# A change to a kernel

A Trainium2 kernel in Tile. Each change is traced through the code before it is run; then its result is given, and at the end why.

## The inputs

From the reference program:

~~~python
D_MODEL = 1024
BATCH = 1
SEQ = 2048
DEPTH = 2
DEC_BATCH = 1
DEC_SEQ = 32
PAST_LEN = 2048
CHUNK = 64
N_MIXERS = 2
N_LAYERS_A = (DEPTH + 1) // 2
N_LAYERS_B = DEPTH // 2
EPS = 1e-6
NEG_INF = -1e30
A_HEADS = 16
A_HEAD_DIM = D_MODEL // A_HEADS
A_BAND_CHUNKS = 8
A_WINDOW = A_BAND_CHUNKS * CHUNK
REL_CLIP = 128
B_HEADS = 16
B_NOPE = 64
B_ROPE = 32
B_VDIM = 64
KV_LORA = 256
Q_LORA = 384
B_IN = Q_LORA + KV_LORA + B_ROPE + B_HEADS * B_VDIM
ROPE_THETA = 10000.0
Q_BLOCK = 128
kernel_name = "hybrid_streaming_band_mla_step"
_drawn_inputs = setup_inputs
def setup_inputs(seed: int = 0) -> dict:
    key = jax.random.key(seed)
    ks = jax.random.split(key, 32)
    f32 = jnp.float32
    def nrm(k, shape, s):
        return jax.random.normal(k, shape, f32) * s
    def gain(k, shape):
        return 1.0 + 0.02 * jax.random.normal(k, shape, f32)
    a_cache = min(A_WINDOW, PAST_LEN)
    D = D_MODEL
    return {
        "x_prompt": nrm(ks[0], (BATCH, SEQ, D), 1.0),
        "x_sample": nrm(ks[1], (DEC_BATCH, DEC_SEQ, D), 1.0),
        "cache_a_k": nrm(ks[2], (N_LAYERS_A, DEC_BATCH, a_cache, A_HEADS, A_HEAD_DIM), 1.0),
        "cache_a_v": nrm(ks[3], (N_LAYERS_A, DEC_BATCH, a_cache, A_HEADS, A_HEAD_DIM), 1.0),
        "cache_mla_ckv": nrm(ks[4], (N_LAYERS_B, DEC_BATCH, PAST_LEN, KV_LORA), 1.0),
        "cache_mla_krope": nrm(ks[5], (N_LAYERS_B, DEC_BATCH, PAST_LEN, B_ROPE), 1.0),
        "c_prompt": nrm(ks[6], (BATCH, D), 1.0),
        "c_sample": nrm(ks[7], (DEC_BATCH, D), 1.0),
        "norm_g": gain(ks[8], (DEPTH, D)),
        "ada_w": nrm(ks[9], (DEPTH, D, 3 * D), 0.5 * D ** -0.5),
        "ada_b": nrm(ks[10], (DEPTH, 3 * D), 0.02),
        "a_w_in": nrm(ks[11], (N_LAYERS_A, D, 4 * D), D ** -0.5),
        "a_g_q": gain(ks[12], (N_LAYERS_A, A_HEAD_DIM)),
        "a_g_k": gain(ks[13], (N_LAYERS_A, A_HEAD_DIM)),
        "a_rel_bias": nrm(ks[14], (N_LAYERS_A, A_HEADS, 2 * REL_CLIP + 1), 0.5),
        "a_w_out": nrm(ks[15], (N_LAYERS_A, D, D), D ** -0.5),
        "b_w_in": nrm(ks[16], (N_LAYERS_B, D, B_IN), D ** -0.5),
        "b_g_cq": gain(ks[17], (N_LAYERS_B, Q_LORA)),
        "b_w_uq": nrm(ks[18], (N_LAYERS_B, Q_LORA, B_HEADS * (B_NOPE + B_ROPE)), Q_LORA ** -0.5),
        "b_g_ckv": gain(ks[19], (N_LAYERS_B, KV_LORA)),
        "b_w_ukv": nrm(ks[20], (N_LAYERS_B, KV_LORA, B_HEADS * (B_NOPE + B_VDIM)), KV_LORA ** -0.5),
        "b_g_qn": gain(ks[21], (N_LAYERS_B, B_NOPE)),
        "b_g_qr": gain(ks[22], (N_LAYERS_B, B_ROPE)),
        "b_g_kn": gain(ks[23], (N_LAYERS_B, B_NOPE)),
        "b_g_kr": gain(ks[24], (N_LAYERS_B, B_ROPE)),
        "b_w_out": nrm(ks[25], (N_LAYERS_B, B_HEADS * B_VDIM, D), (B_HEADS * B_VDIM) ** -0.5),
    }
def setup_inputs(seed=0):
    import zlib
    import numpy as np
    out = dict(_drawn_inputs(seed))
    spreads = {}
    factors = {'cache_a_k': 5.51,
     'cache_a_v': 4.396,
     'cache_mla_ckv': 8.0,
     'cache_mla_krope': 8.0,
     'norm_g': 2.888,
     'a_g_q': 8.0,
     'a_g_k': 2.762,
     'a_rel_bias': 8.0,
     'b_g_cq': 8.0,
     'b_w_uq': 3.88,
     'b_g_ckv': 2.862,
     'b_g_qn': 8.0,
     'b_g_qr': 8.0,
     'b_g_kn': 8.0}
    for name, (base, spread) in spreads.items():
        noise = np.random.default_rng([zlib.crc32(name.encode()), seed]).standard_normal(out[name].shape)
        drawn = base * np.exp(spread * noise) if base else spread * noise
        out[name] = __import__('jax').numpy.asarray(drawn.astype(out[name].dtype))
    for name, factor in factors.items():
        out[name] = (out[name] * factor).astype(out[name].dtype)
    return out
~~~

## The kernel

This version passes the check below. Parts that the changes do not touch are left out, as marked.

~~~python
from contextlib import ExitStack
import concourse.bass as bass
import concourse.tile as tile
from concourse import mybir
from concourse.masks import make_identity
from concourse._compat import with_exitstack
F32 = mybir.dt.float32
F32R = mybir.dt.float32r
AF = mybir.ActivationFunctionType
ALU = mybir.AluOpType
AX = mybir.AxisListType
PSUM = bass.MemoryType.PSUM
DRAM = bass.MemoryType.DRAM
D = 1024
SEQ = 2048
NS = 32
KT = D // 128
EPS = 1e-6
NEG = -1e30
AH = 16
NBLK = SEQ // 512
ASCALE = 64 ** -0.5
BSCALE = 96 ** -0.5
EXT = 1024
def f32(ap):
    return ap if ap.dtype == F32 else ap.bitcast(F32)
def f32r(ap):
    return ap.bitcast(F32R)
def flip(t, c0, c1):
    n = t.shape[1]
    a = t[:, n - c1:n - c0]
    return bass.AP(a.tensor, a.offset + c1 - c0 - 1, [list(a.ap[0]), [-1, c1 - c0]])
@with_exitstack
def trunk(ctx: ExitStack, tc: tile.TileContext, I, O, stop=99):
    nc = tc.nc
    V, S, G, T = nc.vector, nc.scalar, nc.gpsimd, nc.tensor
    def dma(dst, src, eng=nc.sync):
        eng.dma_start(f32(dst), f32(src))
    const = ctx.enter_context(tc.tile_pool(name="const", bufs=1))
# ... lines 40 to 53 stand in the diff
    ones = const.tile([128, 64], F32, name="ones")
    V.memset(ones, 1.0)
    half_ones = const.tile([128, 2, 128], F32R, name="half_ones")
    V.memset(f32(half_ones), 0.0)
    V.tensor_copy(half_ones[:, 0, 0:64], ones[:, 0:64])
    V.tensor_copy(half_ones[:, 1, 64:128], ones[:, 0:64])
    def slot():
        return wp.tile([128, 2, 512], F32R, tag="w", name="w")
    def split(hi, lo, src, hi_eng=S):
        if hi_eng is S:
            S.copy(hi, src)
        else:
            hi_eng.tensor_copy(hi, src)
        G.tensor_tensor(lo, src, f32(hi), ALU.subtract)
    def wpair(srcs, alloc=None, stage=None):
        raw = f32((stage or slot)())
        out = []
        for i, src in enumerate(srcs):
            n = src.shape[-1] if len(src.shape) == 2 else src.shape[1] * src.shape[2]
            dst = raw[:, i, 0:n]
            dma(dst if len(src.shape) == 2 else dst.rearrange("p (a b) -> p a b", b=src.shape[2]), src)
            w = (alloc or slot)()
            split(w[:, 0, 0:n], w[:, 1, 0:n], dst)
            out.append(w)
        return out
    def rstd(ssq, n, inv, rows=128):
        ms = small.tile([128, 16], F32, tag="ms", name="ms")[:rows, :n]
        if isinstance(inv, float):
            V.tensor_scalar(ms, ssq, inv, EPS, ALU.mult, ALU.add)
        else:
            V.tensor_tensor(ms, ssq, inv, ALU.mult)
            V.tensor_scalar(ms, ms, EPS, None, ALU.add)
        y = small.tile([128, 16], F32, tag="rs", name="rs")[:rows, :n]
        t = small.tile([128, 16], F32, tag="rt", name="rt")[:rows, :n]
        S.activation(t, ms, AF.Ln)
        S.activation(y, t, AF.Exp, scale=-0.5)
        V.tensor_tensor(t, y, y, ALU.mult)
        V.scalar_tensor_tensor(t, t, -0.5, ms, ALU.mult, ALU.mult)
        V.scalar_tensor_tensor(y, t, 1.5, y, ALU.add, ALU.mult)
        return y
    def mm3(out, lhs, rhs, start, stop):
        T.matmul(out, lhs[0], rhs[0], start=start, stop=False)
        T.matmul(out, lhs[0], rhs[1], start=False, stop=False)
        T.matmul(out, lhs[1], rhs[0], start=False, stop=stop)
    def bank(tag):
        return psum["pool"].tile([128, 512], F32, tag=tag, name=tag, bufs=psum["bufs"][tag])
    cT = const.tile([128, KT, 2], F32, name="cT")
    dma(cT[:, :, 0], I["c_prompt"].rearrange("o (k p) -> p (o k)", p=128))
    dma(cT[:, :, 1], I["c_sample"].rearrange("o (k p) -> p (o k)", p=128))
    e = small.tile([128, 16], F32, tag="ms", name="e")
    cf = cT.rearrange("p k c -> p (k c)")
    S.activation(e, cf, AF.Exp, scale=-1.0)
    V.tensor_scalar(e, e, 1.0, None, ALU.add)
# ... lines 107 to 110 left out
    def ada(i):
        gn = const.tile([128, KT], F32, name=f"gn{i}")
        dma(gn, I["norm_g"][i].rearrange("(k p) -> p k", p=128))
        gc = const.tile([128, KT, 2], F32, name=f"gc{i}")
        sc = const.tile([128, KT, 2], F32, name=f"sc{i}")
        tmp = f32(slot())
        adab, modr = tmp[0:2, 0, :], tmp[0:2, 1, :]
        for pair in range(3):
            acc = [bank("mm") for _ in range(2)]
            for k in range(KT):
                w = f32(slot()).rearrange("p a b -> p (a b)")
                dma(w, I["ada_w"][i, 128 * k:128 * k + 128, 1024 * pair:1024 * pair + 1024])
                for n in range(2):
                    T.matmul(acc[n][0:2, :], cT[:, k, :], w[:, 512 * n:512 * n + 512],
                             start=(k == 0), stop=(k == KT - 1))
            for n in range(2):
                c0 = 1024 * pair + 512 * n
                dma(adab, bass.AP(I["ada_b"].tensor, I["ada_b"].offset + i * 3 * D + c0,
                                           [[0, 2], [1, 512]]))
                V.tensor_tensor(modr, acc[n][0:2, :], adab, ALU.add)
# ... lines 131 to 134 left out
                for q in range(4):
                    T.transpose(tp[:, 2 * q:2 * q + 2], modr[:, 128 * q:128 * q + 128], ident[0:2, 0:2])
                src = tp[:, 0:8].rearrange("p (k c) -> p k c", c=2)
                ks = slice(4 * n, 4 * n + 4)
                if pair == 0:
                    V.tensor_copy(sc[:, ks, :], src)
                else:
                    V.scalar_tensor_tensor(gc[:, ks, :], src, 1.0,
                                           gn[:, ks].unsqueeze(2).broadcast_to([128, 4, 2]),
                                           ALU.add, ALU.mult)
        gcol.append(gc)
        scol.append(sc)
    def xnorm(x, rows=128):
        sq = small.tile([128, 2], F32, tag="sq", name="sq")
        for n in range(2):
            junk = bank("tp")
            S.activation(junk[:rows, :], x[:, 512 * n:512 * n + 512], AF.Square, accum_out=sq[:rows, n:n + 1])
        s1 = small.tile([128, 1], F32, tag="s1", name="s1")
# ... lines 153 to 161 stand in the diff
            S.activation(h, tp, AF.Identity, bias=scol[layer][:, k, 0:1], scale=gcol[layer][:, k, 0:1])
            split(dst[k][:, 0, :], dst[k][:, 1, :], h, V)
    def to_hsT(xs, layer, dst):
        tp = bank("tp")
        for k in range(KT):
            T.transpose(tp[:, 32 * k:32 * k + 32], xs[:, 128 * k:128 * k + 128], ident[0:32, 0:32])
        h = small.tile([128, KT, 32], F32, tag="hs32", name="hs32", bufs=1)
        src = tp[:, 0:256].rearrange("p (k t) -> p k t", t=32)
        V.tensor_tensor(h, src, gcol[layer][:, :, 1:2].broadcast_to([128, KT, 32]), ALU.mult)
        V.tensor_tensor(h, h, scol[layer][:, :, 1:2].broadcast_to([128, KT, 32]), ALU.add)
        split(dst[:, :, 0:32], dst[:, :, 32:64], h, V)
    ada(0)
    actx = ExitStack()
    at = actx.enter_context(tc.tile_pool(name="at", bufs=2))
    def at1(shape, name, dt=F32, bufs=1):
        return at.tile(shape, dt, tag=name, name=name, bufs=bufs)
    rext_d = dram.tile([AH, EXT], F32, name="rext")
    ext_d = dram.tile([AH, EXT], F32, name="ext")
    rb = wp.tile([128, 2, 512], F32R, tag="w", name="rb")
    rbf = f32(rb).rearrange("p a b -> p (a b)")[0:AH, :]
    rr = wp.tile([128, 2, 512], F32R, tag="w", name="rr")
    rrf = f32(rr).rearrange("p a b -> p (a b)")[0:AH, :]
    V.memset(rbf, 0.0)
    dma(rbf[:, 0:257], I["a_rel_bias"][0])
    V.tensor_copy(rbf[:, 257:EXT], rbf[:, 256:257].broadcast_to([AH, EXT - 257]))
    rev = bass.AP(rbf.tensor, rbf.offset + EXT - 1, [list(rbf.ap[0]), [-1, EXT]])
    V.tensor_copy(rrf, rev)
    dma(ext_d, rbf)
    dma(rext_d, rrf)
    gq = const.tile([128, 1], F32, name="gq")
    gk = const.tile([128, 1], F32, name="gk")
    gkr = const.tile([128, 2, 64], F32, name="gkr")
    for h in range(2):
        dma(gq[64 * h:64 * h + 64, :], I["a_g_q"][0].rearrange("(p o) -> p o", o=1))
        dma(gk[64 * h:64 * h + 64, :], I["a_g_k"][0].rearrange("(p o) -> p o", o=1))
        dma(gkr[:, h, :], bass.AP(I["a_g_k"].tensor, I["a_g_k"].offset, [[0, 128], [1, 64]]))
    V.tensor_scalar(gq, gq, ASCALE, None, ALU.mult)
    zs_d = dram.tile([4, NS, D], F32, name="zs")
    oz_d = dram.tile([8, 128, SEQ], F32, name="oz")
    ca_d = dram.tile([8, 2, 128, 512], F32R, name="carry_k")
    cv_d = dram.tile([8, 128, 1024], F32R, name="carry_v")
    xs = f32(slot()).rearrange("p a b -> p (a b)")[0:NS, :]
    hsT = at1([128, KT, 64], "hsT", F32R)
    dma(xs, I["x_sample"][0])
    xnorm(xs, NS)
    to_hsT(xs, 0, hsT)
    KA = [[at1([128, 512], f"KA{h}{b}", F32R) for b in range(2)] for h in range(2)]
    KG = [[at1([65, 512], f"KG{h}{b}", F32R) for b in range(2)] for h in range(2)]
    for h in range(2):
        for b in range(2):
            V.tensor_scalar(KG[h][b][64:65, :].rearrange("o (a c) -> o a c", c=64),
                            ones[64:65, :].unsqueeze(1).broadcast_to([1, 8, 64]), -1.0, None, ALU.mult)
# ... lines 214 to 357 stand in the diff
        for b in range(2):
            blk = 2 * half + b
            xn = []
            for j in range(4):
                x = f32(slot()).rearrange("p a b -> p (a b)")
                dma(x, xsrc[512 * blk + 128 * j:512 * blk + 128 * j + 128, :])
# ... lines 364 to 370 stand in the diff
            for k in range(0, KT, 2):
                W += wpair([I["a_w_in"][0, 128 * i:128 * i + 128, :].rearrange("p (s c) -> p s c", s=4)
# ... lines 373 to 387 stand in the diff
                for k in range(KT):
                    for n in range(2):
                        T.matmul(p[0:64, :], hsT[:, k, :], W[k][:, n, :],
                                 start=(k == 0 and n == 0), stop=(k == KT - 1 and n == 1))
                zt = at1([NS, 512], "o")
                S.copy(zt, p[32:64, :])
                V.tensor_tensor(zt, p[0:32, :], zt, ALU.add)
                dma(zs_d[:, :, 128 * g:128 * g + 128].rearrange("s t c -> t s c"),
                             zt.rearrange("t (s c) -> t s c", s=4))
                vt = None
            else:
                vt = at1([128, 4, 256], "VT", F32R, 3)
# ... lines 400 to 408 stand in the diff
    if stop <= 1:
        dma(O["dbg"].rearrange("(a b) c -> a b c", a=8), oz_d)
        pctx.close()
        wctx.close()
        return
    sctx = ExitStack()
    sp = sctx.enter_context(tc.tile_pool(name="sp", bufs=1))
    def row(n=NS):
        return f32(slot()).rearrange("p a b -> p (a b)")[0:n, :]
    def sums(src, n, d, rows=NS):
        q = sp.tile([NS, 1024], F32, tag="sqs", name="sqs")[:rows, 0:n * d]
        S.activation(q, src, AF.Square)
        s = small.tile([NS, 16], F32, tag="sss", name="sss")[:rows, 0:n]
        V.tensor_reduce(s, q.rearrange("p (h d) -> p h d", d=d), AX.X, ALU.add)
        return s
    def block_diag(dst, qT, gcl):
        V.memset(f32(dst), 0.0)
        for p2 in range(2):
            for e in range(2):
                rs = slice(64 * e, 64 * e + 64)
                cs = slice(64 * p2 + 32 * e, 64 * p2 + 32 * e + 32)
                src = qT[rs, 0:256].rearrange("p (q r t) -> p q r t", r=2, t=32)[:, :, p2, :]
                hi, lo = dst[rs, :, p2, 0, cs], dst[rs, :, p2, 1, cs]
                S.activation(hi, src, AF.Copy, scale=gcl[rs, 0:1])
                V.scalar_tensor_tensor(lo, src, gcl[rs, 0:1], f32(hi), ALU.mult, ALU.subtract)
# ... lines 434 to 439 left out
    def transposed_p(P, n_keys, PT):
        nt = (n_keys + 127) // 128
        for i0 in range(0, nt, 4):
            b = bank("tp")
            n = min(4, nt - i0)
            for i in range(n):
                c0 = 128 * (i0 + i)
                kk = min(128, n_keys - c0)
                T.transpose(b[0:kk, 128 * i:128 * i + 128], P[:, c0:c0 + kk], ident)
            kk = 128 if n > 1 else min(128, n_keys - 128 * i0)
            assert (n_keys - 128 * i0) >= 128 * n or n == 1
            cs = slice(128 * i0, 128 * (i0 + n))
            S.copy(PT[0:kk, 0, cs], b[0:kk, 0:128 * n])
            V.tensor_tensor(PT[0:kk, 1, cs], b[0:kk, 0:128 * n], f32(PT[0:kk, 0, cs]), ALU.subtract)
    def softmax_rows(sc, n):
        m = small.tile([128, 1], F32, tag="smx", name="smx")
        V.tensor_reduce(m, sc, AX.X, ALU.max)
        V.tensor_scalar(m, m, -1.0, None, ALU.mult)
        l = small.tile([128, 1], F32, tag="sml", name="sml")
        S.activation(sc, sc, AF.Exp, bias=m, accum_out=l)
        V.reciprocal(l, l)
        return l
    def diag_out(o, r, dst, quad):
        for i in range(4):
            c0 = 256 * quad + 64 * i
            S.activation(dst[:, c0:c0 + 64], o[32 * i:32 * i + 32, 64 * i:64 * i + 64], AF.Copy,
                         scale=r[32 * i:32 * i + 32, 0:1])
    def gated_T(o, z, dst):
        e = row()
        S.activation(e, z, AF.Exp, scale=-1.0)
        V.tensor_scalar(e, e, 1.0, None, ALU.add)
# ... lines 471 to 473 left out
        rows_T(o, KT, dst)
    def rows_T(x, nk, dst):
        tp = bank("tp")
        for k in range(nk):
            T.transpose(tp[:, 32 * k:32 * k + 32], x[:, 128 * k:128 * k + 128], ident[0:32, 0:32])
        src = tp[:, 0:32 * nk].rearrange("p (k t) -> p k t", t=32)
        S.copy(dst[:, :, 0:32], src)
        V.tensor_tensor(dst[:, :, 32:64], src, f32(dst[:, :, 0:32]), ALU.subtract)
    def s_proj(lhsT, nk, rhs, n, dst):
        p = bank("mm")
# ... lines 484 to 487 left out
        S.copy(dst, p[32:64, 0:n])
        V.tensor_tensor(dst, p[0:32, 0:n], dst, ALU.add)
# ... lines 490 to 492 left out
    dma(O["av_s"], sv_)
    gkrow = gkr[0:NS, 0:1, :].broadcast_to([NS, 16, 64])
    for t in (sq_, sk_):
        r = rstd(sums(t, 16, 64), 16, 1.0 / 64, NS)
        V.tensor_tensor(t.rearrange("p (h d) -> p h d", d=64), t.rearrange("p (h d) -> p h d", d=64),
                        r.unsqueeze(2).broadcast_to([NS, 16, 64]), ALU.mult)
    BD = sp.tile([128, 4, 2, 2, 128], F32R, name="BD")
    tp = bank("tp")
    for p2 in range(8):
        T.transpose(tp[:, 32 * p2:32 * p2 + 32], sq_[:, 128 * p2:128 * p2 + 128], ident[0:32, 0:32])
    block_diag(BD, tp, gq)
    V.tensor_tensor(sk_.rearrange("p (h d) -> p h d", d=64), sk_.rearrange("p (h d) -> p h d", d=64), gkrow, ALU.mult)
    dma(O["ak_s"], sk_)
    kn = sp.tile([128, KT, 64], F32R, name="kn")
    rows_T(sk_, KT, kn)
    vn = slot(), slot()
    for n in range(2):
        S.copy(vn[n][0:NS, 0, :], sv_[:, 512 * n:512 * n + 512])
        V.tensor_tensor(vn[n][0:NS, 1, :], sv_[:, 512 * n:512 * n + 512], f32(vn[n][0:NS, 0, :]), ALU.subtract)
    os_ = row()
    for quad in range(4):
        qc = slice(256 * quad, 256 * quad + 256)
        kc = f32(slot()).rearrange("p a b -> p (a b)").rearrange("p (t c) -> p t c", c=256)
        dma(kc, I["cache_a_k"][0, 0].rearrange("(t p) h d -> p t (h d)", p=128)[:, :, qc])
        vsrc = I["cache_a_v"][0, 0].rearrange("(t p) h d -> p t (h d)", p=128)
        vs = wpair([vsrc[:, 2 * n:2 * n + 2, qc] for n in range(2)])
        bs = sp.tile([128, 544], F32, tag="bs", name="bs", bufs=2)
        for i in range(4):
            dma(bs[32 * i:32 * i + 32, :], bass.AP(ext_d.tensor, ext_d.offset + (4 * quad + i) * EXT + 97,
                                                   [[1, 32], [1, 544]]))
        s0, s1 = bank("st"), bank("st")
        for p2 in range(2):
            tp = bank("tp")
            for t in range(4):
                T.transpose(tp[:, 128 * t:128 * t + 128], kc[:, t, 128 * p2:128 * p2 + 128], ident)
            kp = slot()
            S.copy(kp[:, 0, :], tp)
            V.tensor_tensor(kp[:, 1, :], tp, f32(kp[:, 0, :]), ALU.subtract)
            knp = kn[:, 2 * quad + p2, :]
            mm3(s0, (BD[:, quad, p2, 0, :], BD[:, quad, p2, 1, :]), (kp[:, 0, :], kp[:, 1, :]), p2 == 0, p2 == 1)
# ... lines 533 to 535 left out
        V.tensor_tensor(sc[:, 0:512], s0, flip(bs, 0, 512), ALU.add)
        V.tensor_tensor(sc[:, 512:544], s1[:, 0:NS], flip(bs, 512, 544), ALU.add)
# ... lines 538 to 540 left out
        o = bank("av")
        vals = [(vs[t // 2][:, 0, 256 * (t % 2):256 * (t % 2) + 256], vs[t // 2][:, 1, 256 * (t % 2):256 * (t % 2) + 256])
                for t in range(4)]
        c0 = 256 * (quad % 2)
        vals.append((vn[quad // 2][0:NS, 0, c0:c0 + 256], vn[quad // 2][0:NS, 1, c0:c0 + 256]))
        pv_blocks(o[:, 0:256], PT, vals, 544)
        diag_out(o, r, os_, quad)
    ozsT = slot()[:, 0, :].rearrange("p (k t) -> p k t", t=64)
    gated_T(os_, sz_, ozsT)
    if stop <= 2:
        dma(O["dbg"][0:NS, 0:1024], os_)
    sctx.close()
    pctx.close()
    if stop <= 2:
        wctx.close()
        return
    pctx = psum_pool(mm=3, tp=3)
    ada(1)
    x1_d = dram.tile([SEQ, D], F32, name="x1")
    h1_d = dram.tile([16, 128, KT * 256], F32R, name="h1")
    sz_d = dram.tile([KT, 128, SEQ], F32, name="sz")
    cctx = ExitStack()
    cp = cctx.enter_context(tc.tile_pool(name="cp", bufs=1))
    def ct(shape, name, dt=F32, bufs=1):
        return cp.tile(shape, dt, tag=name, name=name, bufs=bufs)
    def cslot():
        return cp.tile([128, 2, 512], F32R, tag="cw", name="cw", bufs=14)
    def gate_tile(i, c, n):
        g = ct([128, D], "gate") if c == 0 else ct([128, D], "x", bufs=5)
        dma(g[0:n, :], bass.AP(gate_d[i].tensor, gate_d[i].offset + c * D, [[0, n], [1, D]]))
        return g
    def out_sample(W, gates, xs_src, dst):
        for n in range(2):
            t = ct([128, 512], "ot", bufs=2)[0:NS, :]
            s_proj(ozsT, KT, lambda k, hl: W[2 * k + n][:, hl, :], 512, t)
            cs = slice(512 * n, 512 * n + 512)
            V.tensor_tensor(t, t, gates[0:NS, cs], ALU.mult)
            V.tensor_tensor(dst[:, cs], xs_src[:, cs], t, ALU.add)
    gp, gs = gate_tile(0, 0, 128), gate_tile(0, 1, NS)
    def wrows(w_dram, k, c0, alloc=None, stage=None):
        return wpair([w_dram[128 * k:128 * k + 128, c0 + 512 * n:c0 + 512 * n + 512] for n in range(2)], alloc, stage)
    W = []
    for k in range(KT):
        W += wrows(I["a_w_out"][0], k, 0)
    xs1 = ct([128, D], "x", bufs=5)[0:NS, :]
    dma(xs1, I["x_sample"][0])
    out_sample(W, gs, xs1, xs1)
    WZ = []
    for k in range(KT):
        WZ += wrows(I["b_w_in"][0], k, 672, slot if k < 5 else cslot)
    hsn = ct([128, D], "x", bufs=5)[0:NS, :]
    V.tensor_copy(hsn, xs1)
    xnorm(hsn, NS)
    hs1T = ct([128, KT, 64], "hs1T", F32R)
    to_hsT(hsn, 1, hs1T)
    zs1 = ct([128, D], "x", bufs=5)[0:NS, :]
    for n in range(2):
        s_proj(hs1T, KT, lambda k, hl: WZ[2 * k + n][:, hl, :], 512, zs1[:, 512 * n:512 * n + 512])
    xs1_d = dram.tile([NS, D], F32, name="xs1_d")
    zs1_d = dram.tile([NS, D], F32, name="zs1_d")
    hs1_d = dram.tile([128, KT * 64], F32R, name="hs1_d")
    dma(xs1_d, xs1)
    dma(zs1_d, zs1)
    dma(hs1_d, hs1T.rearrange("p k t -> p (k t)"))
    def out_tile(W, ozt, n, xt, gp):
        p = bank("mm")
        cs = slice(512 * n, 512 * n + 512)
        for k in range(KT):
            oz = ozt[k // 4]
            ks = slice(128 * (k % 4), 128 * (k % 4) + 128)
            mm3(p, (oz[:, 0, ks], oz[:, 1, ks]), (W[2 * k + n][:, 0, :], W[2 * k + n][:, 1, :]), k == 0, k == KT - 1)
        t = ct([128, 512], "ot", bufs=2)
        V.tensor_tensor(t, p, gp[:, cs], ALU.mult)
        V.tensor_tensor(xt[:, cs], xt[:, cs], t, ALU.add)
    def oz_tile(src_d, tok, alloc, stage=None):
        return wpair([src_d[4 * a:4 * a + 4, :, tok:tok + 128].rearrange("g p t -> p g t") for a in range(2)],
                     alloc, stage)
    def xstage():
        return ct([128, D], "x", bufs=5).rearrange("p (a b) -> p a b", a=2)
    for blk in range(NBLK):
        xn = []
        for j in range(4):
            tok = 512 * blk + 128 * j
            x = ct([128, D], "x", bufs=5)
            dma(x, xsrc[tok:tok + 128, :])
            ozt = oz_tile(oz_d, tok, slot, xstage)
            for n in range(2):
                out_tile(W, ozt, n, x, gp)
            dma(x1_d[tok:tok + 128, :], x)
# ... lines 630 to 636 stand in the diff
                    hT[k][:, a, :].rearrange("p (j t) -> p j t", j=4))
        for c in range(KT):
            p = bank("mm")
            c0 = 128 * (c % 4)
            for k in range(KT):
                wz = WZ[2 * k + c // 4]
                mm3(p, (wz[:, 0, c0:c0 + 128], wz[:, 1, c0:c0 + 128]), (hT[k][:, 0, :], hT[k][:, 1, :]),
                    k == 0, k == KT - 1)
            e = ct([128, 512], "ze", bufs=2)
            S.activation(e, p, AF.Exp, scale=-1.0)
            V.tensor_scalar(e, e, 1.0, None, ALU.add)
            V.reciprocal(e, e)
            V.tensor_tensor(e, p, e, ALU.mult)
            dma(sz_d[c, :, 512 * blk:512 * blk + 512], e)
    if stop <= 3:
        dma(O["dbg"], x1_d)
        dma(O["y_s"], xs1)
    cctx.close()
    pctx.close()
    if stop <= 3:
        wctx.close()
        return
    wctx.close()
    pctx = psum_pool(mm=2, tp=6)
    ectx = ExitStack()
    ep = ectx.enter_context(tc.tile_pool(name="ep", bufs=1))
# ... lines 663 to 670 left out
    stg = gctx.enter_context(tc.tile_pool(name="stg", bufs=3))
    def wtile(k, w_dram, c0, n, name):
        w = et([128, 2, n], f"{name}{k}", F32R)
        raw = stg.tile([128, 2048], F32, tag="raw", name="raw")[:, 0:n]
        dma(raw, w_dram[128 * k:128 * k + 128, c0:c0 + n])
        split(w[:, 0, :], w[:, 1, :], raw)
        return w
    WT = [wtile(k, I["b_w_in"][0], 0, 672, "wt") for k in range(KT)]
    WQ = [wtile(k, I["b_w_uq"][0], 0, 1536, "wq") for k in range(3)]
    WK = [wtile(k, I["b_w_ukv"][0], 0, 2048, "wk") for k in range(2)]
    gctx.close()
    def bcast_row(name, src, n):
        t = et([128, n], name)
        dma(t, bass.AP(src.tensor, src.offset, [[0, 128], [1, n]]))
        return t
    gcq = bcast_row("gcq", I["b_g_cq"], 384)
    gckv = bcast_row("gckv", I["b_g_ckv"], 256)
    gkr_ = bcast_row("gkr_", I["b_g_kr"], 32)
    gqr = bcast_row("gqr", I["b_g_qr"], 32)
    gqn = et([128, 1], "gqn")
    gkn = et([128, 1], "gkn")
    for h in range(2):
        dma(gqn[64 * h:64 * h + 64, :], I["b_g_qn"][0].rearrange("(p o) -> p o", o=1))
        dma(gkn[64 * h:64 * h + 64, :], I["b_g_kn"][0].rearrange("(p o) -> p o", o=1))
# ... lines 695 to 702 left out
    def rope_tables(tok, rows):
        cs = et([128, 32], "cs", bufs=2)[0:rows, :]
        dma(cs, I["rope"][tok:tok + rows, :])
        t = et([128, 4, 32], "rt4", bufs=6)[0:rows]
        for h in range(2):
            hs = slice(16 * h, 16 * h + 16)
            V.tensor_copy(t[:, 0, hs], cs[:, 0:16])
            V.tensor_scalar(t[:, 1, hs], cs[:, 16:32], -1.0 if h == 0 else 1.0, None, ALU.mult)
        V.tensor_tensor(t[:, 2, :], t[:, 0, :], gqr[0:rows, :], ALU.mult)
        for h in range(2):
            hs, ho = slice(16 * h, 16 * h + 16), slice(16 - 16 * h, 32 - 16 * h)
            V.tensor_tensor(t[:, 3, hs], t[:, 1, hs], gqr[0:rows, ho], ALU.mult)
        return t
    def rotate(dst, x, c, s, rows, n):
# ... lines 717 to 719 left out
        for h in range(2):
            V.tensor_tensor(a2[:, :, h, :], x2[:, :, 1 - h, :],
                            s[:, 16 * h:16 * h + 16].unsqueeze(1).broadcast_to([rows, n, 16]), ALU.mult)
        V.tensor_tensor(dst, x, c.unsqueeze(1).broadcast_to([rows, n, 32]), ALU.mult)
        G.tensor_tensor(dst, dst, a, ALU.add)
# ... lines 725 to 742 left out
    def hl_pair(dst_hi, dst_lo, src, scale=None):
# ... lines 744 to 749 left out
    def q_norm(p, n, rows, tab, qn, qr):
        pv = p.rearrange("p (h d) -> p h d", d=96)
        sq = et([128, 512], "sq", bufs=2)[0:rows, 0:96 * n]
# ... lines 753 to 763 left out
    def k_norm(p, n, rows, dst, pitch=128):
        pv = p.rearrange("p (h d) -> p h d", d=pitch)[:, :, 0:64]
        sq = et([128, 512], "sq", bufs=2)[0:rows, 0:64 * n].rearrange("p (h d) -> p h d", d=64)
# ... lines 767 to 773 left out
    fp = fctx.enter_context(tc.tile_pool(name="fs", bufs=1))
# ... lines 775 to 801 left out
    tp = bank("tp")
# ... lines 803 to 806 left out
    tp = bank("tp")
    for p2 in range(8):
        T.transpose(tp[:, 32 * p2:32 * p2 + 32], ks_n[:, 128 * p2:128 * p2 + 128], ident[0:32, 0:32])
    src = tp[:, 0:256].rearrange("p (k t) -> p k t", t=32)
# ... lines 811 to 813 left out
    tp = bank("tp")
# ... lines 815 to 819 left out
    def rope_stack(src, n, dst):
        lo = st_([32, 512], "rlo", F32R)[:, 0:n]
# ... lines 822 to 826 left out
    tp = bank("tp")
# ... lines 828 to 838 left out
    for kb in range(SEQ // 512):
        ck = et([128, 2, 2, 512], "CK", F32R)
        krc = st_([96, 512], "krn", F32R)
        raw = st_([128, 4, 256], "raw")
# ... lines 843 to 851 left out
        tp = bank("tp")
# ... lines 853 to 855 left out
        for quad in range(4):
            tk = [bank("tp") for _ in range(2)]
            for j in range(4):
                js = slice(128 * j, 128 * j + 128)
# ... lines 860 to 868 left out
            for p2 in range(2):
                kp = et([128, 2, 512], "hl", F32R, 3)
# ... lines 871 to 883 left out
    for blk in range(NBLK):
# ... lines 885 to 889 left out
        for j in range(4):
            js = slice(128 * j, 128 * j + 128)
            tok = 512 * blk + 128 * j
            hT = pt([128, KT, 2, 128], "h1", F32R, 2)
# ... lines 894 to 914 left out
        for quad in range(4):
            tq = [bank("tp") for _ in range(3)]
            for j in range(4):
                js = slice(128 * j, 128 * j + 128)
# ... lines 919 to 931 left out
            tk = [bank("tp") for _ in range(2)]
            VT = pt([128, 4, 4, 128], "VT", F32R)
            for j in range(4):
                js = slice(128 * j, 128 * j + 128)
# ... lines 936 to 944 left out
            for p2 in range(2):
                kp = et([128, 2, 512], "hl", F32R, 3)
# ... lines 947 to 954 left out
    pctx = psum_pool(mm=2, tp=3, av=2)
# ... lines 956 to 958 left out
    def slot():
# ... lines 960 to 968 left out
    for c in range(2):
        w = sp.tile([128, 2, 1024], F32R, name=f"wv{c}")
        src = I["b_w_ukv"][0, 128 * c:128 * c + 128, :].rearrange("p (h d) -> p h d", d=128)[:, :, 64:128]
        raw = row(128)
# ... lines 973 to 989 left out
        tp = bank("tp")
        for c in range(2):
            T.transpose(tp[:, 128 * c:128 * c + 128], cx[:, 128 * c:128 * c + 128], ident)
        src = tp[:, 0:256].rearrange("p (c t) -> p c t", c=2)
# ... lines 994 to 1018 left out
    pctx = psum_pool(tp=1, st=4, av=2, pl=1)
    bctx = ExitStack()
    at = bctx.enter_context(tc.tile_pool(name="bt", bufs=1))
# ... lines 1022 to 1030 left out
    for pair in range(8):
        kv = []
        for h in range(2):
            hd = 2 * pair + h
            hs = slice(64 * h, 64 * h + 64)
# ... lines 1036 to 1041 left out
        for blk in range(NBLK):
# ... lines 1043 to 1045 left out
            m8 = at1([128, 8], "m8", bufs=2)
            Q = []
            for h in range(2):
                hd = 2 * pair + h
                hs, rs = slice(64 * h, 64 * h + 64), slice(32 * (hd % 4), 32 * (hd % 4) + 32)
# ... lines 1051 to 1059 left out
                for j in range(4):
                    js = slice(128 * j, 128 * j + 128)
                    for c in range(blk + 1):
                        w = 512 if c < blk else 128 * j + 128
                        X = bank("st")
# ... lines 1065 to 1067 left out
                        dst = mp[:, j, c:c + 1] if blk else m8[:, 4 * h + j:4 * h + j + 1]
# ... lines 1069 to 1071 left out
            tm = bank("tp")
            T.transpose(tm[0:8, 0:128], m8, ident)
            mt = at1([8, 128], "mt", F32R, 2)
# ... lines 1075 to 1077 left out
            pl = bank("pl")
            av = []
            for h in range(2):
# ... lines 1081 to 1084 left out
                acc = at1([128, 512], "acc", bufs=2)
                nt = 4 * blk + 4
                for t in range(nt):
# ... lines 1088 to 1090 left out
                    st = bank("st")
# ... lines 1092 to 1096 left out
                    P = acc if t == 0 else at1([128, 512], "P", bufs=3)
                    Ph = at1([128, 512], "Ph", F32R, 3)
                    Pl = at1([128, 512], "Pl", F32R, 3)
# ... lines 1100 to 1109 left out
                ah, al = at1([128, 512], "Ph", F32R, 3), at1([128, 512], "Pl", F32R, 3)
# ... lines 1111 to 1129 left out
    pctx = psum_pool(mm=4)
    cctx = ExitStack()
    cp = cctx.enter_context(tc.tile_pool(name="fp", bufs=1))
# ... lines 1133 to 1162 left out
def kernel(**inputs):
# ... lines 1164 to 1167 left out
    arrays, I, O = {}, {}, {}
    inputs = {n: np.ascontiguousarray(inputs[n]) for n in INS}
    inputs.update(host_consts())
    for name, a in inputs.items():
        arrays[f"in_{name}"] = a
        I[name] = nc.dram_tensor(f"in_{name}", a.shape, mybir.dt.from_np(a.dtype), kind="ExternalInput").ap()
    for name, shape, _ in OUTS:
        O[name] = nc.dram_tensor(f"out_{name}", shape, F32, kind="ExternalOutput").ap()
# ... lines 1176 to 1179 left out
~~~

## The check

Each version is built for the chip and then run in the instruction-level simulator with its race detector on. The run must end, and the outputs must be finite and agree with the reference within bounds. A version can fail by a data race, a semaphore race, a deadlock, NaN or inf, wrong values, a read of memory that it has not written, or a refusal by the build. The simulator fills memory that was never written with NaN and refuses most reads of bytes that still belong to an earlier tile. Tile gives a tile its slot at its first write; tiles of one tag take their slots in the order in which the code first writes them, while other ready work may be reordered; a deadlock over slots is found when the kernel is built.

## Change 1, to the kernel above

~~~diff
--- before.py
+++ after.py
@@ -40,14 +40,14 @@
     small = ctx.enter_context(tc.tile_pool(name="small", bufs=4))
     dram = ctx.enter_context(tc.tile_pool(name="dram", bufs=1, space=DRAM))
     wctx = ExitStack()
-    wp = wctx.enter_context(tc.tile_pool(name="wp", bufs=28))
+    wp = wctx.enter_context(tc.tile_pool(name="wp", bufs=26))
     psum = {}
     def psum_pool(**bufs):
         es = ExitStack()
         psum["pool"] = es.enter_context(tc.tile_pool(name="ps", bufs=1, space=PSUM))
         psum["bufs"] = bufs
         return es
-    pctx = psum_pool(mm=2, tp=2, st=2, av=2)
+    pctx = psum_pool(mm=2, tp=1, st=3, av=2)
     S.preload_act_table_set("natural_log_exp_and_others")
     ident = const.tile([128, 128], F32, name="ident")
     make_identity(nc, ident)
@@ -153,9 +153,9 @@
         V.tensor_tensor(s1[:rows, :], sq[:rows, 0:1], sq[:rows, 1:2], ALU.add)
         r = rstd(s1[:rows, :], 1, 1.0 / D, rows)
         V.tensor_scalar(x, x, r, None, ALU.mult)
-    def to_hT(xn, layer, dst, h32):
+    def to_hT(xn, layer, dst, h32, tag):
         for k in range(KT):
-            tp = bank("tp")
+            tp = bank(tag)
             for j in range(4):
                 T.transpose(tp[:, 128 * j:128 * j + 128], xn[j][:, 128 * k:128 * k + 128], ident)
             h = h32()
@@ -214,144 +214,156 @@
     def a_step(g, blk, hT, W, kv_prev):
         cur, prv = blk % 2, 1 - blk % 2
         VT = at1([128, 4, 256], "VT", F32R, 3)
-        tq, tk = bank("tp"), bank("tp")
+        QH, QL = at1([128, 512], "QH", F32R), at1([128, 512], "QL", F32R)
+        KH, KL = at1([128, 512], "KH", F32R), at1([128, 512], "KL", F32R)
+        raw = at1([128, 4, 384], "raw")
         for j in range(4):
             p = bank("mm")
             js = slice(128 * j, 128 * j + 128)
             for k in range(KT):
                 mm3(p[:, 0:384], (hT[k][:, 0, js], hT[k][:, 1, js]),
                     (W[k][:, 0, 0:384], W[k][:, 1, 0:384]), k == 0, k == KT - 1)
-            sq = at1([128, 256], "sqr")
-            S.activation(sq, p[:, 0:256], AF.Square)
-            s4 = small.tile([128, 4], F32, tag="s4", name="s4")
-            V.tensor_reduce(s4, sq.rearrange("p (h d) -> p h d", d=64), AX.X, ALU.add)
-            r = rstd(s4, 4, 1.0 / 64)
-            qk = at1([128, 256], "qk", bufs=2)
-            V.tensor_tensor(qk.rearrange("p (h d) -> p h d", d=64), p[:, 0:256].rearrange("p (h d) -> p h d", d=64),
-                            r.unsqueeze(2).broadcast_to([128, 4, 64]), ALU.mult)
-            pv = p[:, 256:384].rearrange("p (h d) -> p h d", d=64)
-            v4 = VT[:, j, :].rearrange("p (a d) -> p a d", d=64)
-            vhi, vlo = v4[:, 0::3, :], v4[:, 1:3, :]
-            S.copy(vhi, pv)
-            V.tensor_tensor(vlo, pv, f32(vhi), ALU.subtract)
-            if blk == NBLK - 1:
-                vo = at1([128, 256], "sqr")[:, 0:128]
-                V.tensor_copy(vo, p[:, 256:384])
-                dma(O["av_p"][js, 128 * g:128 * g + 128], vo)
-                ko = at1([128, 256], "sqr")[:, 0:128]
-                G.tensor_tensor(ko, qk[:, 128:256], gkr.rearrange("p h d -> p (h d)"), ALU.mult)
-                dma(O["ak_p"][js, 128 * g:128 * g + 128], ko)
-            T.transpose(tq[:, js], qk[:, 0:128], ident)
-            T.transpose(tk[:, js], qk[:, 128:256], ident)
+            S.copy(raw[:, j, :], p[:, 0:384])
         pz = bank("mm")
         for k in range(KT):
             mm3(pz, (W[k][:, 0, 384:512], W[k][:, 1, 384:512]), (hT[k][:, 0, :], hT[k][:, 1, :]),
                 k == 0, k == KT - 1)
         z = at1([128, 512], "z", bufs=2)
-        ez = at1([128, 512], "ez", bufs=2)
         S.copy(z, pz)
-        S.activation(ez, pz, AF.Exp, scale=-1.0)
-        QH, QL = at1([128, 512], "QH", F32R), at1([128, 512], "QL", F32R)
-        KH, KL = at1([128, 512], "KH", F32R), at1([128, 512], "KL", F32R)
-        for hi, lo, src, gcl in ((QH, QL, tq, gq), (KH, KL, tk, gk)):
-            S.activation(hi, src, AF.Copy, scale=gcl[:, 0:1])
-            V.scalar_tensor_tensor(lo, src, gcl[:, 0:1], f32(hi), ALU.mult, ALU.subtract)
+        qk = at1([128, 4, 256], "qk")
+        S.activation(qk, raw[:, :, 0:256], AF.Square)
+        qk4 = qk.rearrange("p j (h d) -> p j h d", d=64)
+        s16 = small.tile([128, 16], F32, tag="s16", name="s16")
+        V.tensor_reduce(s16.rearrange("p (j h) -> p j h", j=4), qk4, AX.X, ALU.add)
+        r = rstd(s16, 16, 1.0 / 64)
+        V.tensor_tensor(qk4, raw[:, :, 0:256].rearrange("p j (h d) -> p j h d", d=64),
+                        r.rearrange("p (j h) -> p j h", j=4).unsqueeze(3).broadcast_to([128, 4, 4, 64]), ALU.mult)
+        for i, hi, lo, gcl in ((1, KH, KL, gk), (0, QH, QL, gq)):
+            tp = bank("tp")
+            for j in range(4):
+                T.transpose(tp[:, 128 * j:128 * j + 128], qk[:, j, 128 * i:128 * i + 128], ident)
+            S.activation(hi, tp, AF.Copy, scale=gcl[:, 0:1])
+            V.scalar_tensor_tensor(lo, tp, gcl[:, 0:1], f32(hi), ALU.mult, ALU.subtract)
+        pv = raw[:, :, 256:384]
+        v4 = VT.rearrange("p j (a d) -> p j a d", d=64)
+        for h in range(2):
+            pvh, vhi, vlo = pv[:, :, 64 * h:64 * h + 64], v4[:, :, 3 * h, :], v4[:, :, 1 + h, :]
+            V.tensor_copy(vhi, pvh)
+            G.tensor_tensor(vlo, pvh, f32(vhi), ALU.subtract)
+        if blk == NBLK - 1:
+            dma(O["av_p"].rearrange("(j p) c -> p j c", p=128)[:, :, 128 * g:128 * g + 128], pv)
+            ko = raw[:, :, 0:128]
+            G.tensor_tensor(ko.rearrange("p j (h d) -> p j h d", d=64), qk4[:, :, 2:4, :],
+                            gkr.unsqueeze(1).broadcast_to([128, 4, 2, 64]), ALU.mult)
+            dma(O["ak_p"].rearrange("(j p) c -> p j c", p=128)[:, :, 128 * g:128 * g + 128], ko)
         QA, QG = [], []
         for h in range(2):
             hs = slice(64 * h, 64 * h + 64)
             a = at1([128, 512], f"QA{h}", F32R)
             b = at1([65, 512], f"QG{h}", F32R)
-            dma(KA[h][cur][0:64, :], KH[hs, :])
-            dma(KA[h][cur][64:128, :], KL[hs, :])
             dma(KG[h][cur][0:64, :], KH[hs, :])
+            dma(b[0:64, :], QH[hs, :])
+            dma(KA[h][cur][0:64, :], KL[hs, :])
             dma(a[0:64, :], QH[hs, :])
-            dma(a[64:128, :], QH[hs, :])
-            dma(b[0:64, :], QL[hs, :])
+            dma(KA[h][cur][64:128, :], KH[hs, :])
+            dma(a[64:128, :], QL[hs, :])
             QA.append(a)
             QG.append(b)
         if blk == 1:
             dma(ca_d[g, 0], KH)
             dma(ca_d[g, 1], KL)
             dma(cv_d[g], VT.rearrange("p a b -> p (a b)"))
-        m8 = at1([128, 8], "m8", bufs=2)
-        md = at1([128, 8], "md", bufs=2)
+        accs = []
+        ob = at1([128, 512], "o")
         for h in range(2):
-            Y = bank("st")
+            hs, ho = slice(64 * h, 64 * h + 64), slice(64 - 64 * h, 128 - 64 * h)
+            qh, kc, kp = QG[h][0:64, :], KG[h][cur][0:64, :], KG[h][prv][0:64, :]
+            m4 = at1([128, 4], "m4", bufs=2)
+            md = at1([128, 4], "md", bufs=2)
+            far = []
             for j in range(4):
                 js = slice(128 * j, 128 * j + 128)
-                T.matmul(Y[:, js], QA[h][0:64, js], KA[h][cur][0:64, js], start=True, stop=True)
-            for j in range(4):
-                js = slice(128 * j, 128 * j + 128)
-                first = blk == 0 and j == 0
-                V.tensor_tensor_reduce(Y[:, js], Y[:, js], flip(BQ[h], 512, 640), op0=ALU.add, op1=ALU.max,
-                                       scale=1.0, scalar=-3e38,
-                                       accum_out=(m8 if first else md)[:, 4 * h + j:4 * h + j + 1])
-            for j in range(4):
-                if blk == 0 and j == 0:
+                n = 384 if blk > 0 else 128 * max(j - 1, 0)
+                if n == 0:
                     continue
-                js = slice(128 * j, 128 * j + 128)
                 X = bank("st")
-                c0 = 512 - 128 * j
+                nc_ = 128 * max(j - 1, 0)
                 if blk > 0:
-                    T.matmul(X[:, 0:c0], QA[h][0:64, js], KA[h][prv][0:64, 128 * j:512], start=True, stop=True)
-                if j > 0:
-                    T.matmul(X[:, c0:512], QA[h][0:64, js], KA[h][cur][0:64, 0:128 * j], start=True, stop=True)
-                lo = 0 if blk > 0 else c0
-                V.tensor_tensor_reduce(X[:, lo:512], X[:, lo:512], flip(BQ[h], lo, 512), op0=ALU.add, op1=ALU.max,
-                                       scale=1.0, scalar=md[:, 4 * h + j:4 * h + j + 1],
-                                       accum_out=m8[:, 4 * h + j:4 * h + j + 1])
-        tm = bank("tp")
-        T.transpose(tm[0:8, 0:128], m8, ident)
-        mt = at1([8, 128], "mt", F32R, 2)
-        V.tensor_copy(mt, tm[0:8, 0:128])
-        for h in range(2):
-            dma(QG[h][64:65, :].rearrange("o (j t) -> o j t", j=4), mt[4 * h:4 * h + 4, :])
-        pl = bank("tp")
-        av = []
-        for h in range(2):
+                    T.matmul(X[:, 0:n - nc_], qh[:, js], kp[:, 128 * j:128 * j + n - nc_], start=True, stop=True)
+                    V.memset(X[64:128, 0:64], NEG)
+                if nc_ > 0:
+                    T.matmul(X[:, n - nc_:n], qh[:, js], kc[:, 0:nc_], start=True, stop=True)
+                V.tensor_reduce(md[:, j:j + 1], X[:, 0:n], AX.X, ALU.max)
+                far.append(j)
+            for j0 in (0, 2):
+                Y = bank("st")
+                for j in (j0, j0 + 1):
+                    js = slice(128 * j, 128 * j + 128)
+                    y0 = 256 * (j - j0)
+                    if j > 0:
+                        T.matmul(Y[:, y0:y0 + 256], qh[:, js], kc[:, 128 * j - 128:128 * j + 128], start=True, stop=True)
+                    else:
+                        if blk > 0:
+                            T.matmul(Y[:, y0:y0 + 128], qh[:, js], kp[:, 384:512], start=True, stop=True)
+                        T.matmul(Y[:, y0 + 128:y0 + 256], qh[:, js], kc[:, 0:128], start=True, stop=True)
+                for j in (j0, j0 + 1):
+                    y0 = 256 * (j - j0)
+                    c0 = 128 if blk == 0 and j == 0 else 0
+                    yy = Y[:, y0 + c0:y0 + 256]
+                    V.tensor_tensor_reduce(yy, yy, flip(BQ[h], c0, 256), op0=ALU.add, op1=ALU.max, scale=1.0,
+                                           scalar=md[:, j:j + 1] if j in far else -3e38, accum_out=m4[:, j:j + 1])
+            tm = bank("st")
+            T.transpose(tm[0:4, 0:128], m4, ident)
+            mt = at1([4, 128], "mt", F32R, 2)
+            V.tensor_copy(mt, tm[0:4, 0:128])
+            dma(QG[h][64:65, :].rearrange("o (j t) -> o j t", j=4), mt)
             o = bank("av")
-            av.append(o)
-            acc = at1([128, 512], "acc", bufs=2)
+            acc = at1([128, 512], "acc", bufs=3)
+            accs.append(acc)
             tiles = [(1, t) for t in range(4)] if blk == 0 else \
                 [x for t in range(4) for x in ((0, 3 - t), (1, t))]
             for n, (c, t) in enumerate(tiles):
                 q0, w = (128 * t, 512 - 128 * t) if c else (0, 128 * t + 128)
-                b0 = 0 if c else 512 - 128 * t
                 src = cur if c else prv
                 ks = slice(128 * t, 128 * t + 128)
                 qs = slice(q0, q0 + w)
                 st = bank("st")
                 T.matmul(st[:, 0:w], KA[h][src][:, ks], QA[h][:, qs], start=True, stop=False)
                 T.matmul(st[:, 0:w], KG[h][src][:, ks], QG[h][:, qs], start=False, stop=True)
-                V.tensor_tensor(st[:, 0:w], st[:, 0:w], flip(BT[h], b0, b0 + w), ALU.add)
-                P = acc if n == 0 else at1([128, 512], "P", bufs=2)
+                if c:
+                    b1 = min(256, w)
+                    V.tensor_tensor(st[:, 0:b1], st[:, 0:b1], flip(BT[h], 0, b1), ALU.add)
+                else:
+                    if t == 3:
+                        V.tensor_tensor(st[:, 0:128], st[:, 0:128], flip(BT[h], 128, 256), ALU.add)
+                    V.memset(st[0:64, w - 64:w], NEG)
+                P = acc if n == 0 else at1([128, 512], "P", bufs=3)
                 Ph = at1([128, 512], "Ph", F32R, 3)
                 Pl = at1([128, 512], "Pl", F32R, 2)
                 S.activation(P[:, 0:w], st[:, 0:w], AF.Exp)
                 S.activation(Ph[:, 0:w], st[:, 0:w], AF.Exp)
-                G.tensor_tensor(Pl[:, 0:w], P[:, 0:w], f32(Ph[:, 0:w]), ALU.subtract)
+                V.tensor_tensor(Pl[:, 0:w], P[:, 0:w], f32(Ph[:, 0:w]), ALU.subtract)
                 if n > 0:
                     G.tensor_tensor(acc[:, qs], acc[:, qs], P[:, 0:w], ALU.add)
                 vt = (VT if c else kv_prev)[:, t, 128 * h:128 * h + 128]
                 T.matmul(o[:, qs], vt, Ph[:, 0:w], start=(n == 0), stop=False)
                 T.matmul(o[:, qs], vt, Pl[:, 0:w], start=False, stop=(n == len(tiles) - 1))
+            S.copy(ob[hs, :], o[ho, :])
+            V.tensor_tensor(ob[hs, :], o[hs, :], ob[hs, :], ALU.add)
+        pl = bank("st")
+        for h in range(2):
             ah, al = at1([128, 512], "Ph", F32R, 3), at1([128, 512], "Pl", F32R, 2)
-            split(ah, al, acc)
+            split(ah, al, accs[h])
             T.matmul(pl, half_ones[:, h, :], ah, start=(h == 0), stop=False)
             T.matmul(pl, half_ones[:, h, :], al, start=False, stop=(h == 1))
-        finish(pl, av, z, ez, oz_d[g, :, 512 * blk:512 * blk + 512])
-        return VT
-    def finish(pl, av, z, ez, dst):
+        ez = at1([128, 512], "ez")
+        S.activation(ez, z, AF.Exp, scale=-1.0)
         V.scalar_tensor_tensor(ez, ez, 1.0, pl, ALU.add, ALU.mult)
         V.reciprocal(ez, ez)
         G.tensor_tensor(z, z, ez, ALU.mult)
-        o = at1([128, 512], "o")
-        S.copy(o[0:64, :], av[0][64:128, :])
-        S.copy(o[64:128, :], av[1][0:64, :])
-        V.tensor_tensor(o[0:64, :], av[0][0:64, :], o[0:64, :], ALU.add)
-        V.tensor_tensor(o[64:128, :], av[1][64:128, :], o[64:128, :], ALU.add)
-        V.tensor_tensor(o, o, z, ALU.mult)
-        dma(dst, o)
+        G.tensor_tensor(ob, ob, z, ALU.mult)
+        dma(oz_d[g, :, 512 * blk:512 * blk + 512], ob)
+        return VT
     xsrc = I["x_prompt"][0]
     for half in range(2):
         hT = []
@@ -364,7 +376,7 @@
                 xnorm(x)
                 xn.append(x)
             dst = [slot() for _ in range(KT)]
-            to_hT(xn, 0, dst, lambda: at1([128, 512], "P", bufs=2))
+            to_hT(xn, 0, dst, lambda: at1([128, 512], "P", bufs=3), "st")
             hT.append(dst)
         for g in range(8):
             W = []
@@ -373,15 +385,17 @@
                             [:, :, 128 * g:128 * g + 128] for i in (k, k + 1)])
             BQ, BT = [], []
             for h in range(2):
-                bq = at1([128, 640], f"BQ{h}")
-                bt = at1([128, 640], f"BT{h}")
-                dma(bt, bass.AP(rext_d.tensor, rext_d.offset + (2 * g + h) * EXT + EXT - 768, [[1, 128], [1, 640]]))
-                dma(bq, bass.AP(ext_d.tensor, ext_d.offset + (2 * g + h) * EXT + 1, [[1, 128], [1, 640]]))
-                for c0 in (576, 0):
-                    r0 = 64 if c0 == 576 else 0
-                    V.memset(bt[r0:r0 + 64, c0:c0 + 64], NEG)
-                    V.memset(bq[r0:r0 + 64, c0:c0 + 64], NEG)
-                BQ.append(bq)
+                bq = at1([128, 257], f"BQ{h}", bufs=2)
+                bt = at1([128, 257], f"BT{h}", bufs=2)
+                r0 = (2 * g + h) * EXT
+                dma(bt, bass.AP(rext_d.tensor, rext_d.offset + r0 + EXT - 385, [[1, 128], [1, 257]]))
+                dma(bq[:, 0:256], bass.AP(ext_d.tensor, ext_d.offset + r0 + 1, [[1, 128], [1, 256]]))
+                dma(bq[:, 256:257], bass.AP(ext_d.tensor, ext_d.offset + r0 + 256, [[0, 128], [1, 1]]))
+                V.tensor_scalar(bt[:, 1:257], bt[:, 1:257], bt[:, 0:1], None, ALU.subtract)
+                V.tensor_scalar(bq[:, 0:256], bq[:, 0:256], bq[:, 256:257], None, ALU.subtract)
+                V.memset(bt[64:128, 193:257], NEG)
+                V.memset(bq[0:64, 0:64], NEG)
+                BQ.append(bq[:, 0:256])
                 BT.append(bt)
             if half == 0:
                 p = bank("mm")
@@ -400,9 +414,9 @@
                 dma(vt.rearrange("p a b -> p (a b)"), cv_d[g])
                 for h in range(2):
                     hs = slice(64 * h, 64 * h + 64)
-                    dma(KA[h][1][0:64, :], ca_d[g, 0, hs, :])
-                    dma(KA[h][1][64:128, :], ca_d[g, 1, hs, :])
                     dma(KG[h][1][0:64, :], ca_d[g, 0, hs, :])
+                    dma(KA[h][1][0:64, :], ca_d[g, 1, hs, :])
+                    dma(KA[h][1][64:128, :], ca_d[g, 0, hs, :])
             for b in range(2):
                 vt = a_step(g, 2 * half + b, hT[b], W, vt)
     actx.close()
@@ -630,7 +644,7 @@
             xnorm(x)
             xn.append(x)
         hT = [cslot() for i in range(KT)]
-        to_hT(xn, 1, hT, lambda: ct([128, 512], "ot", bufs=2))
+        to_hT(xn, 1, hT, lambda: ct([128, 512], "ot", bufs=2), "tp")
         for k in range(KT):
             for a in range(2):
                 dma(h1_d[4 * blk:4 * blk + 4, :, 256 * k + 128 * a:256 * k + 128 * a + 128].rearrange("j p t -> p j t"),
~~~

### Trace

1. The diff in order.
 - `wp` goes from `bufs=28` to `bufs=26`. Slots are 4096 bytes per partition.
 - PSUM becomes `mm=2, tp=1, st=3, av=2`.
 - `to_hT` gets a `tag`.
 - `a_step` copies projections to `raw` [128,4,384]. Square, reduce and `rstd` run over 16 columns, and `qk` becomes [128,4,256]. There is one `tp` per operand.
 - The halves of `KA` are exchanged, and `QA[64:128]` and `QG[0:64]` exchange `QH` and `QL`. The row max is split into far `X` and near `Y`, with `m4`/`md` per head. Score bias is applied only near the diagonal.
 - `finish` is folded in, using `ob`, `ez`, and `pl` from `st`.
 - `BQ`/`BT` become 257 columns with `bufs=2`, holding differences from the clipped bias.
 - The carry reload follows the exchange. The later `to_hT` call passes `"tp"`.

2. PSUM banks: 2+1+3+2 = 8, all of the eight banks the Trainium skill's PSUM page gives. Could one `tp` bank starve anything? In `a_step`, each `tp` is read by the `S.activation` and the `V.scalar_tensor_tensor` before the next trip's transposes. `xnorm` uses it as junk, and the prompt `to_hT` takes `st`. In the printed sample code each `tp` is consumed before the next is written. `s0, s1` hold two of three `st` banks. No cycle here.

3. SBUF space in the `at` phase.
 - The old tags that change are `sqr` 1024, `qk` 2048, `BQ`/`BT` 4·2560 = 10240, `ez` 4096, `acc` 4096, `P` 4096. Together they take 25600 bytes.
 - The new ones are `raw` 6144, `qk` 4096, `BQ`/`BT` 8·1056 = 8448 (1028 padded to a multiple of 32), `ez` 2048, `acc` 6144, `P` 6144. Together they take 33024.
 - Growth is 7424, against 2·4096 = 8192 given back by `wp`. The small pool's `s16` adds a couple of hundred bytes. The total shrinks.

4. Does the exchanged layout still give the product? `KA` = [KL; KH] with `QA` = [QH; QL] gives KL·QH + KH·QL. `KG` = [KH; -1] with `QG` = [QH; m] gives KH·QH - m. The sum is unchanged. The reload puts `ca_d[g,0]` (KH) in `KG` and `KA[64:128]`, and `ca_d[g,1]` (KL) in `KA[0:64]`, so it matches.

5. Key ranges of the max.
 - For blk > 0, j=0: X covers `kp` 0..383, and Y covers `kp` 384..511 and `kc` 0..127.
 - j=1: X covers `kp` 128..511, Y covers `kc` 0..255.
 - j=3: X covers `kp` 384..511 and `kc` 0..255, Y covers `kc` 256..511.
 - For blk 0, j=0 and j=1 have n=0 and seed with -3e38. Column `c0=128` skips the unwritten quarter of Y for j=0. j=2 has n=128 and j=3 has n=256.
 - Each `md` column read was written, as `j in far` guards it. Every matmul there has `start=True`, so cleared written-bits cost nothing.

6. Bias indices. `bq[p,c] = ext[1+p+c]`, and the flip gives column x the entry 256+p-x. With query 128j+p and key 128j-128+x, that is q-k+128, as it should be. The mask `bq[0:64, 0:64]` lands on x = 192..255, the later chunk. `X[64:128, 0:64]` masks the oldest chunk, which the old columns 576..639 did. Subtracting `ext[256]` shifts every score of a head by one constant, and softmax ignores it. For `bt`, `rext` offset 639+p+c equals `ext[384-p-c]`. Column 0 with p in 0..127 reads `ext[384-p]` ≥ index 257, which is the clipped value. Flip column x reads c = 256-x, giving `ext[128-p+x]`, which is correct for query offset x and key p. `bt[64:128, 193:257]` masks x = 0..63 for keys 64..127, again correct.

7. Operands: `G.tensor_tensor` touches only SBUF (`pvh`, `ob`, `z`, `qk4`). PSUM reads are by V and S. `ob[hs]` takes one PSUM input plus one SBUF input. In `pl`, both matmul groups accumulate on one `st` bank with a single `start`. These are legal.

8. Now `wp` slots, phase by phase, at 26. In the half loop, `hT` holds 2·8 = 16 slots and `W` holds 8, so 24. The stage `raw` is the 25th, and each `raw` is released once both its splits are done. `a_step` takes no `slot()`. The next group's `W` waits only for the previous steps. This phase fits.

9. The sample phase: `hT` and `W` are released, and the printed tiles (rows, `vn`, `os_`, `kc`, `vs`, `kp`) are a modest number. `ozsT` survives as one slot. The omitted lines 490-492 and 533-540 do not show a larger demand.

10. The output phase: `for k in range(KT): W += wrows(I["a_w_out"][0], k, 0)` gives two slots per k with the default allocator, so 16. They are read by `out_sample` and again in every trip of `for blk` by `out_tile(W, ozt, n, x, gp)`, so none is released before the last block.

11. `WZ += wrows(I["b_w_in"][0], k, 672, slot if k < 5 else cslot)`: k = 0..4 gives 10 more slots. All are read by `wz = WZ[2 * k + c // 4]` in each `blk` trip, so they live as long. 16 + 10 = 26 already fills the pool, before any stage tile.

12. Run it by hand. After k=3 the pool holds 16 + 8 = 24, taking `ozsT` as released after `out_sample`. At k=4, `raw` is the 25th (both halves loaded by `dma`) and `w` for i=0 is the 26th. `w` for i=1 needs a 27th. Could `raw` be freed first? Its second half is read by `split(w[:, 0, 0:n], w[:, 1, 0:n], dst)`, the very instruction that first writes that `w`. So `raw` waits for the split and the split waits for a slot.

13. Could a `W` slot free up instead? Its last reader is `out_tile` in the last block. `ozt = oz_tile(oz_d, tok, slot, xstage)` there takes two further slots of the same tag, first written later in code order. Those cannot be given before `WZ`'s, so no `W` slot returns. The loop itself needs 16 + 10 + 2 = 28, exactly the old constant, and 26 cannot satisfy it even if staging were free. `cw` with 14 holds 6 of `WZ` plus 8 of `hT` and lends nothing.

14. Weighing: the arithmetic, layout, masks and PSUM use of the rewritten step close. The slot shortage in the unchanged output phase is certain on every schedule, and is met when the kernel is built, before any simulation. The forecast is a slot deadlock on tag `w` of pool `wp`.

Verdict before the run: it deadlocks (chance of passing: 3 in 100).

### Result

The version deadlocked.

~~~text
DeadlockException: Deadlock detected!
Tile w_17532 (needed by I-17533, InstTensorCopy from kernel.py::64) is waiting for a slot of tag 'w' (without tag= or offset=, a tile's tag is its name) of pool 'wp' (bufs=26); all of that tag's slots are held by w_17374, w_17378, w_17383, w_17387, w_17392, w_17396, w_17401, w_17405, w_17410, w_17414, w_17419, w_17423, w_17428, w_17432, w_17437, w_17441, w_17492, w_17496, w_17501, w_17505, w_17510, w_17514, w_17519, w_17523, w_17526, w_17528.
If the tiles on a line above must be live at the same time, raise bufs= for their tag or give some of them another tag.
  line 1190, in kernel: with tile.TileContext(nc) as tc:
~~~

## Trying a fix

Steps 10 to 13 found this fault. The 26 holders of tag 'w' are 16 tiles of W, 8 of WZ, and for k=4 the stage w_17526 and the first half w_17528. The second half, w_17532, has no slot, and the fall from 28 to `bufs=26` set it off. Two of WZ must move.

~~~diff
--- before.py
+++ after.py
@@ -234,5 +234,5 @@
         S.activation(qk, raw[:, :, 0:256], AF.Square)
         qk4 = qk.rearrange("p j (h d) -> p j h d", d=64)
-        s16 = small.tile([128, 16], F32, tag="s16", name="s16")
+        s16 = small.tile([128, 16], F32, tag="s16", name="s16", bufs=1)
         V.tensor_reduce(s16.rearrange("p (j h) -> p j h", j=4), qk4, AX.X, ALU.add)
         r = rstd(s16, 16, 1.0 / 64)
@@ -579,5 +579,5 @@
         return cp.tile(shape, dt, tag=name, name=name, bufs=bufs)
     def cslot():
-        return cp.tile([128, 2, 512], F32R, tag="cw", name="cw", bufs=14)
+        return cp.tile([128, 2, 512], F32R, tag="cw", name="cw", bufs=16)
     def gate_tile(i, c, n):
         g = ct([128, D], "gate") if c == 0 else ct([128, D], "x", bufs=5)
@@ -602,5 +602,5 @@
     WZ = []
     for k in range(KT):
-        WZ += wrows(I["b_w_in"][0], k, 672, slot if k < 5 else cslot)
+        WZ += wrows(I["b_w_in"][0], k, 672, slot if k < 4 else cslot)
     hsn = ct([128, D], "x", bufs=5)[0:NS, :]
     V.tensor_copy(hsn, xs1)
~~~

`wp` now needs 16 + 8 + 2 = 26 slots in the block loop, and at most 25 besides `ozsT` while staging. `cw` holds 8 of WZ and 8 of hT, 16. The two pools together keep 42 slots, so the output phase should fit. That phase looks close to full, so `s16` gets one buffer to keep `small` from growing. The remaining risk is a value or race fault in the rewritten step that the build failure hid. Chance of passing: 88 in 100.

The patched version passed the check.

The run confirms that 26 `wp` and 16 `cw` slots order and fit, and shows no race or wrong value in the rewritten step; the patched version was not run on a chip. The patch cures the fault. "Two of WZ must move" is too strong: with 16 in `cw`, `ozt` could go there and the stage tiles elsewhere. No run shows that `bufs=1` on `s16` is needed.

## Why change 1 failed

The deciding rule is the message's: a tile waits until one of its tag's slots is released. By the code, slots held by tiles that are read in every `blk` trip are not released before the last block. A stage tile likewise stays until its last split has been given a slot to write. Before the change, `bufs=28` on `wp` protected the unchanged `k < 5` and `bufs=14` lines.

On a chip. The build stops while the instructions are being ordered, so no program exists and nothing reaches a chip.

The trace in hindsight. The forecast was right. Steps 10 to 13 decided it, and step 12 names the exact tile. The space sums in step 3 recount to 25600 and 33024, a growth of 7424 against 8192 returned.

Step 9 rested partly on left-out lines. The stop in the output phase shows that slot ordering got past the sample phase, and the patched version, with the same 26 slots in `wp`, settles that phase. It also settles, in the simulator, the doubts over PSUM tags, bias indices and masks, since it keeps the rewritten step. No run showed a second fault.

To carry over. When a pool's `bufs` is lowered for one phase, recount every later phase that draws on the same tag, and compare its peak with the new `bufs`. While the weights are loaded, the peak is the tiles already held, plus the stage tile and the tiles its splits first write. In the loop, it is the tiles read throughout, plus what each trip holds at once. The larger of the two must fit.
